# A change to a kernel

A Trainium2 kernel in Tile for eight cores. Each change is traced through the code before it is run; then its result is given, and at the end why.

## The inputs

From the reference program:

~~~python
D_MODEL = 1024
BATCH = 1
SEQ = 1024
DEPTH = 1
GRID_W = 64
CTX_LEN = 256
N_FOURIER_GROUPS = 4
FOURIER_GROUP_W = 128
FOURIER_W = N_FOURIER_GROUPS * FOURIER_GROUP_W
N_HEADS = 8
QK_NOPE = 64
QK_ROPE = 32
HEAD_QK = QK_NOPE + QK_ROPE
V_DIM = 64
Q_LORA = 256
KV_LORA = 128
MLA_W = N_HEADS * V_DIM
N_BRANCH = 2
D_FF = 4 * D_MODEL
D_IN = FOURIER_W + Q_LORA + KV_LORA + QK_ROPE + N_BRANCH * D_MODEL
ROPE_THETA = 10000.0
Q_BLOCK = 128
EPS = 1e-6
kernel_name = "hybrid_fourier_mla_dit_block"
_drawn_inputs = setup_float32
def setup_float32(seed: int = 0) -> dict:
    key = jax.random.key(0)
    ks = jax.random.split(key, 24)
    D, L = D_MODEL, DEPTH
    def w(k, shape, fan_in, mult=1.0):
        return jax.random.normal(k, shape, jnp.float32) * (mult * fan_in ** -0.5)
    def gain(k, shape):
        return 1.0 + 0.05 * jax.random.normal(k, shape, jnp.float32)
    return {
        "x": jax.random.normal(ks[0], (BATCH, SEQ, D), jnp.float32),
        "c": jax.random.normal(ks[1], (BATCH, D), jnp.float32),
        "ctx": jax.random.normal(ks[2], (BATCH, CTX_LEN, D), jnp.float32),
        "c_ctx": jax.random.normal(ks[3], (D,), jnp.float32),
        "ada_w": w(ks[4], (L, D, 6 * D), D, 0.5),
        "ada_b": 0.02 * jax.random.normal(ks[5], (L, 6 * D), jnp.float32),
        "norm1_g": gain(ks[6], (L, D)),
        "norm2_g": gain(ks[7], (L, D)),
        "w_in": w(ks[8], (L, D, D_IN), D),
        "b_gate": 0.02 * jax.random.normal(ks[9], (L, N_BRANCH * D), jnp.float32),
        "w_fourier": w(ks[10], (L, FOURIER_W, D), FOURIER_W),
        "q_norm_g": gain(ks[11], (L, Q_LORA)),
        "w_qb": w(ks[12], (L, Q_LORA, N_HEADS * HEAD_QK), Q_LORA),
        "kv_norm_g": gain(ks[13], (L, KV_LORA)),
        "w_kvb": w(ks[14], (L, KV_LORA, N_HEADS * (QK_NOPE + V_DIM)), KV_LORA),
        "q_gain": gain(ks[15], (L, HEAD_QK)),
        "k_gain": gain(ks[16], (L, HEAD_QK)),
        "w_mla_o": w(ks[17], (L, MLA_W, D), MLA_W),
        "w_out": w(ks[18], (L, D, D), D),
        "w_up": w(ks[19], (L, D, D_FF), D),
        "w_down": w(ks[20], (L, D_FF, D), D_FF),
    }
def setup_float32(seed=0):
    import zlib
    import numpy as np
    out = dict(_drawn_inputs(seed))
    spreads = {}
    factors = {'ctx': 8.0,
     'c_ctx': 6.662,
     'norm1_g': 7.972,
     'b_gate': 23.109,
     'q_norm_g': 8.0,
     'w_qb': 3.945,
     'kv_norm_g': 8.0,
     'q_gain': 8.0,
     'k_gain': 8.0,
     'norm2_g': 4.965}
    for name, (base, spread) in spreads.items():
        noise = np.random.default_rng([zlib.crc32(name.encode()), seed]).standard_normal(out[name].shape)
        drawn = base * np.exp(spread * noise) if base else spread * noise
        out[name] = __import__('jax').numpy.asarray(drawn.astype(out[name].dtype))
    for name, factor in factors.items():
        out[name] = (out[name] * factor).astype(out[name].dtype)
    return out
def setup_inputs():
    return {k: jnp.asarray(v).astype(jnp.bfloat16) for k, v in setup_float32(0).items()}
~~~

## The kernel

This version passes the check below. Parts that the changes do not touch are left out, as marked.

~~~python
import numpy as np
import ml_dtypes
import concourse.bass as bass
from concourse import mybir
BF = mybir.dt.bfloat16
F32 = mybir.dt.float32
F16 = mybir.dt.float16
ACTF = mybir.ActivationFunctionType
ALU = mybir.AluOpType
AX = mybir.AxisListType
CORES = ("core_a", "core_b", "hbm")
KB = 1024
def input_shard_spec():
    return {
        "x": (None, CORES, None),
        "ctx": (None, CORES, None),
        "c": (None, CORES),
        "c_ctx": (CORES,),
# ... lines 19 to 24 stand in the diff
    row, col = (n // 64).astype(np.float32), (n % 64).astype(np.float32)
    freqs = (10000.0 ** (-np.arange(8, dtype=np.float32) / 8)).astype(np.float32)
    ar, ac = row[:, None] * freqs[None], col[:, None] * freqs[None]
    ang = np.concatenate([ar, ar, ac, ac], axis=-1)
    return np.cos(ang).astype(np.float32), np.sin(ang).astype(np.float32)
def constants():
    cos, sin = rope_tables()
    sgn = np.array([-1.0] * 8 + [1.0] * 8 + [-1.0] * 8 + [1.0] * 8, np.float32)
    ktab = np.concatenate([cos, sin * sgn], axis=1)
    xr = np.ones((128, 16), np.float32)
    yc = np.ones((128, 64), np.float32)
    rows, cols = np.arange(16) * 64, np.arange(64)
# ... lines 37 to 53 left out
    ident = np.eye(128)
# ... lines 55 to 60 left out
    ch = np.concatenate([ident, np.cos(t2), -np.sin(t2), comb], axis=1)
# ... lines 62 to 67 left out
def _block(tc, nc, ins, outs):
# ... lines 69 to 75 left out
    PE, ACT, DVE, POOL, SP = nc.tensor, nc.scalar, nc.vector, nc.gpsimd, nc.sync
    SYNC = mybir.DependencyInfo(mybir.DependencyClass.Sync, mybir.DependencyReason.DATA)
    MUL, ADD, MAX, MIN = ALU.mult, ALU.add, ALU.max, ALU.min
    with (
        tc.sbuf_pool(name="arena", bufs=1) as arena,
        tc.sbuf_pool(name="shared", bufs=1) as shp,
        tc.sbuf_pool(name="misc", bufs=1) as mp,
        tc.psum_pool(name="ps", bufs=1) as psp,
    ):
# ... lines 85 to 94 stand in the diff
        ada2 = at([128, 4096], BF, "ada2", 64)
        w_qkv = at([128, 8, 416], BF, "w_qkv", 72)
# ... lines 97 to 105 left out
        ZT = at([128, 4, 256], F16, "ZT", 108)
# ... lines 107 to 112 left out
        table = at([128, 16, 64], F32, "table", 124)
        hT = at([128, 8, 160], F16, "hT", 128)
# ... lines 115 to 121 stand in the diff
        ya = at([128, 8, 128], BF, "ya", 145)
        yT = at([128, 8, 128], BF, "yT", 147)
        attT = at([128, 4, 128], F16, "attT", 149)
        rls = [at([128, 512], BF, f"rl{i}", 150 + i) for i in range(2)]
        oss = [at([128, 256], BF, f"os{i}", 152 + 0.5 * i) for i in range(2)]
        rs2 = at([128, 128], F32, "rs2", 153)
        h2as = [at([128, 128], F32, f"h2a{i}", 153.5 + 0.5 * i) for i in range(2)]
        oTs = [at([128, 128], BF, f"oT{i}", 154.5 + 0.25 * i) for i in range(2)]
        xf = at([128, 4096], BF, "xf", 155)
        xq = at([128, 2048], BF, "xq", 163)
        xk = at([128, 2560], BF, "xk", 167)
# ... lines 133 to 141 stand in the diff
        cb = mp.tile([128, 512], BF, name="cb")
        ident, nident, ones, sel = (cb[:, 128 * i : 128 * i + 128] for i in range(4))
# ... lines 144 to 154 left out
        def wload(out, in_, depth=3):
            d = SP.dma_start(out=out, in_=in_)
            if len(loads) >= depth:
                tc.add_manual_dep(d.ins, loads[-depth].ins.name, SYNC, reason="prefetch depth")
            loads.append(d)
# ... lines 160 to 172 left out
        eps = mp.tile([128, 4], F32, name="eps")
# ... lines 174 to 181 left out
        sc = mp.tile([32, 224], F16, name="sc")
        kT = mp.tile([97, 1280], F16, name="kT")
        qT = mp.tile([97, 1024], F16, name="qT")
# ... lines 185 to 188 left out
        DVE.memset(sc[:, 160:192], 0.0)
        DVE.memset(snk[96:128, 160:320], 0.0)
        DVE.memset(kT[96:97, :], 1.0)
# ... lines 192 to 199 stand in the diff
                inc = cc.remote_dma_broadcast_einops(dst, src, remote_sem=sem[s], repeat=pat)
                cc.wait_inc(sem[s], inc, acquire=[dst])
            POOL.dma_start(out=vecA[0:48, :], in_=rows(ins["ada_b"][0]))
            POOL.dma_start(out=vecA[48:56, :], in_=rows(ins["norm1_g"][0]))
            POOL.dma_start(out=vecs[83:84, 0:96], in_=ins["k_gain"][0:1, :])
            POOL.dma_start(out=vecs[82:83, :], in_=rows(ins["kv_norm_g"][0]))
            POOL.dma_start(out=vecs[80:82, :], in_=rows(ins["q_norm_g"][0]))
            POOL.dma_start(out=vecs[96:97, 0:96], in_=ins["q_gain"][0:1, :])
            POOL.dma_start(out=vecs[64:80, :], in_=rows(ins["b_gate"][0]))
            POOL.dma_start(out=vecs[0:8, :], in_=rows(ins["norm2_g"][0]))
# ... lines 210 to 230 left out
            for i in range(4):
                wload(ada2[:, 1024 * i : 1024 * i + 1024], ins["ada_w"][0][:, 2048 + 1024 * i : 3072 + 1024 * i])
            load_g(3)
            for i in range(4):
                wload(w_mo[:, i : i + 1, :], wm_d[:, i : i + 1, :])
            for i in range(8):
                wload(w_out[:, i : i + 1, :], wo_d[:, i : i + 1, :])
            wu_d, wd_d = kpn(ins["w_up"][0]), kpn(ins["w_down"][0])
            ce = mp.tile([128, 2], F32, name="ce")
            csl = mp.tile([128, 2], F16, name="csl")
            ACT.activation(out=ce[:], in_=csil[:], func=ACTF.Exp, scale=-1.0)
# ... lines 242 to 248 stand in the diff
            DVE.tensor_copy(out=mp1[:], in_=mps1[:, 0:32])
            gather(mp1a[:], mp1[:], 0)
            ssc = mp.tile([32, 1], F32, name="ssc")
            def rstd(out, bias, **kw):
                ACT.activation(out=out, in_=out, func=ACTF.Ln, bias=bias)
                ACT.activation(out=out, in_=out, func=ACTF.Exp, scale=-0.5)
            ACT.activation(out=junk1[:], in_=x_sb[:], func=ACTF.Square, scale=1.0 / 32.0, accum_out=ss1[:, 0:1])
            rstd(ss1[:, 0:1], eps[:, 0:1])
            ACT.activation(out=junk1[0:32, :], in_=ctx_sb[:], func=ACTF.Square, scale=1.0 / 32.0, accum_out=ssc[:])
            rstd(ssc[:], eps[0:32, 0:1])
            DVE.tensor_scalar(out=xn[:], in0=x_sb[:], scalar1=ss1[:, 0:1], scalar2=None, op0=MUL)
            warm = ps("warm", "s")
# ... lines 261 to 267 stand in the diff
            DVE.tensor_copy(out=vTA[:], in_=vpa[:, 0:56])
            xT = mp.tile([128, 8, 128], BF, name="xT")
# ... lines 270 to 276 stand in the diff
            b1 = mp.tile([128, 8, 2], F32, name="b1")
            a1 = mp.tile([128, 8, 2], F32, name="a1")
            DVE.tensor_tensor(out=a1[:], in0=m1v[:, 8:16, :], in1=vTA[:, 8:16].unsqueeze(2).broadcast_to([128, 8, 2]), op=ADD)
            DVE.scalar_tensor_tensor(out=a1[:], in0=a1[:], scalar=1.0, in1=vTA[:, 48:56].unsqueeze(2).broadcast_to([128, 8, 2]), op0=ADD, op1=MUL)
            DVE.tensor_tensor(out=b1[:], in0=m1v[:, 0:8, :], in1=vTA[:, 0:8].unsqueeze(2).broadcast_to([128, 8, 2]), op=ADD)
            for k in range(8):
# ... lines 283 to 289 stand in the diff
                PE.transpose(tpc[:, 32 * k : 32 * k + 32], ctxn[:, 128 * k : 128 * k + 128], idh[0:32, 0:32])
            for k in range(8):
                pq_mm(k)
            for k in range(8):
                ACT.activation(out=hT[:, k, 128:160], in_=tpc[:, 32 * k : 32 * k + 32], func=ACTF.Identity, scale=a1[:, k, 1:2], bias=b1[:, k, 1:2])
# ... lines 295 to 297 left out
                    DVE.tensor_copy(out=vecs[96:97, o : o + 8], in_=vecs[96:97, i : i + 8])
# ... lines 299 to 310 stand in the diff
            ACT.activation(out=junk[:, 0:128], in_=pq[:, 256:384], func=ACTF.Square, scale=float(128 ** -0.5), accum_out=ss2[:, 1:2])
            ACT.activation(out=junk[:, 0:256], in_=pq[:, 0:256], func=ACTF.Square, scale=1.0 / 16.0, accum_out=ss2[:, 0:1])
            ACT.activation(out=junk[0:32, 0:128], in_=pc[0:32, 0:128], func=ACTF.Square, scale=float(128 ** -0.5), accum_out=ss2[0:32, 2:3])
            ACT.activation(out=ss2[:], in_=ss2[:], func=ACTF.Ln, bias=eps[:, 0:1])
            ACT.activation(out=ss2[:], in_=ss2[:], func=ACTF.Exp, scale=-0.5)
            kv4 = "p (a h e) -> p a h e"
            kgs = kgp[:, 0:32].rearrange(kv4, a=2, h=2)
            kgd = kgb[:, 32:64].rearrange(kv4, a=2, h=2)
            DVE.tensor_copy(out=kgb[:, 0:32], in_=kgp[:, 0:32])
# ... lines 320 to 342 left out
            ACT.copy(out=snk[0:96, 160:320], in_=tk[0:96, 160:320])
            DVE.tensor_scalar(out=snk[:, 0:160], in0=tk[:, 0:160], scalar1=vT[:, 82:83], scalar2=None, op0=MUL)
            gather(gk, snk[:], 1)
# ... lines 346 to 348 left out
            for k in range(2):
                DVE.tensor_scalar(out=snq[:, 128 * k : 128 * k + 128], in0=tq[:, 128 * k : 128 * k + 128], scalar1=vT[:, 80 + k : 81 + k], scalar2=None, op0=MUL)
            gather(gq, snq[:], 2)
            pf = ps("pf", "s")
            for k in range(8):
# ... lines 354 to 360 stand in the diff
            nb = mp.tile([128, 16], F32, name="nb")
            gates = mp.tile([128, 16, 128], BF, name="gates")
            DVE.tensor_scalar(out=nb[:], in0=vT[:, 64:80], scalar1=-1.0, scalar2=None, op0=MUL)
            def gate_units(c, pg, o):
                def unit(j):
                    for k in range(8):
                        PE.matmul(
                            pg[:, o + 128 * j : o + 128 * j + 128],
                            lhsT=w_g[c][:, k, 128 * j : 128 * j + 128],
                            rhs=hT[:, k, 0:128],
                            start=(k == 0),
                            stop=(k == 7),
                        )
                return [lambda j=j: unit(j) for j in range(4)]
            def gate_copy(c, pg, o):
                DVE.tensor_copy(out=gt[c][:], in_=pg[:, o : o + 512].rearrange("p (j t) -> p j t", j=4))
            def gate_exp(c, pg=None, o=0):
                for j in range(4):
# ... lines 379 to 386 stand in the diff
                dst = wq[:, kk, 96:128].rearrange(kv4, a=2, h=2)
                DVE.tensor_copy(out=dst[:, :, 0, :], in_=src[:, :, 1, :])
                DVE.tensor_copy(out=dst[:, :, 1, :], in_=src[:, :, 0, :])
            DVE.tensor_tensor(out=vT[0:64, 96:97], in0=vT[0:64, 96:97], in1=vT[0:64, 83:84], op=MUL)
            qx = mp.tile([128, 16], F32, name="qx")
            DVE.tensor_scalar(out=qx[:], in0=qtab[:, 0:16], scalar1=vT[:, 96:97], scalar2=1.0 / 16.0, op0=MUL, op1=MUL)
            POOL.tensor_tensor(
                out=table[:],
                in0=qx[:].unsqueeze(2).broadcast_to([128, 16, 64]),
                in1=qtab[:, 16:80].unsqueeze(1).broadcast_to([128, 16, 64]),
                op=MUL,
# ... lines 398 to 400 left out
            def k_views(ch):
                if ch < 2:
# ... lines 403 to 416 stand in the diff
                DVE.tensor_tensor(out=sqs[ch][64:96, 0:n].rearrange("p (r t) -> p r t", r=r), in0=krw, in1=krw, op=MUL)
# ... lines 418 to 433 stand in the diff
                    PE.matmul(pv_[:, 64 * i : 64 * i + 64], lhsT=lhs, rhs=wkv[:, 64:128], start=True, stop=True)
# ... lines 435 to 448 stand in the diff
            def q_rs(ch):
                ACT.activation(out=rsT[ch][:], in_=lnT[ch][:], func=ACTF.Exp, scale=-0.5, bias=eps[:, 3:4])
            def q_tab(ch):
                DVE.tensor_tensor(out=U[ch][:], in0=qw[ch][:, 0:512], in1=tabf[:, 512 * ch : 512 * ch + 512], op=MUL)
            def q_pu(ch):
                pu.append(ps(f"pu{ch}", "t"))
                PE.matmul(pu[ch][0:96, :], lhsT=comb, rhs=U[ch][:], start=True, stop=True)
            def q_fin(ch):
                DVE.tensor_tensor(out=qT[0:96, 512 * ch : 512 * ch + 512], in0=pu[ch][0:96, :], in1=rsT[ch][0:96, :], op=MUL)
            fy = mp.tile([128, 4, 128], F16, name="fy")
            mf = mp.tile([128, 8, 128], BF, name="mf")
            def dft_unit(pz, h, g):
                gg = 2 * h + g
# ... lines 462 to 468 stand in the diff
                    PE.matmul(py[:, 128 * g : 128 * g + 128], lhsT=C128, rhs=ZT[:, g, 0:128], start=True, stop=False)
                    PE.matmul(py[:, 128 * g : 128 * g + 128], lhsT=nS128, rhs=ZT[:, g, 128:256], start=False, stop=True)
                return py
# ... lines 472 to 657 stand in the diff
                PE.transpose(ta[:, 128 * g : 128 * g + 128], attv[:, 128 * g : 128 * g + 128], idh)
            DVE.tensor_copy(out=attT[:], in_=ta[:, 0:512].rearrange("p (g t) -> p g t", g=4))
            for h in range(2):
# ... lines 661 to 665 left out
                DVE.tensor_tensor(out=ya[:, sl, :], in0=pao[:, 0:512].rearrange("p (j t) -> p j t", j=4), in1=gates[:, 8 + 4 * h : 12 + 4 * h, :], op=MUL)
                DVE.tensor_tensor(out=yT[:, sl, :], in0=ya[:, sl, :], in1=mf[:, sl, :], op=ADD)
            md2 = mp.tile([128, 32], F32, name="md2")
            DVE.tensor_reduce(out=md2[:], in_=mp2a[:].rearrange("p r j -> p j r"), axis=AX.X, op=ADD)
            DVE.tensor_tensor(out=md2[:], in0=md2[:], in1=vTA[:, 16:48], op=ADD)
# ... lines 671 to 677 stand in the diff
                    lhsT=w_out[:, k, 128 * j : 128 * j + 128],
# ... lines 679 to 681 left out
                    skip_group_check=True,
                )
# ... lines 684 to 690 stand in the diff
                        wo_mm(j, k)
                for j in (2 * jp, 2 * jp + 1):
                    DVE.scalar_tensor_tensor(out=x2T[:, j, :], in0=pxt[jp][:, 128 * (j % 2) : 128 * (j % 2) + 128], scalar=g1[:, j : j + 1], in1=xT[:, j, :], op0=MUL, op1=ADD)
                    ACT.activation(out=x2s[:, j, :], in_=x2T[:, j, :], func=ACTF.Square)
            for j in range(8):
                PE.matmul(pss[:, 0:128], lhsT=ones, rhs=x2s[:, j, :], start=(j == 0), stop=(j == 7))
            ACT.activation(out=rs2[:], in_=pss[:, 0:128], func=ACTF.Ln, scale=1.0 / 1024.0, bias=eps[:, 0:1])
            ACT.activation(out=rs2[:], in_=rs2[:], func=ACTF.Exp, scale=-0.5)
            for j in range(8):
# ... lines 700 to 751 stand in the diff
~~~

## The check

Each version is built for the chip and then run in the instruction-level simulator with its race detector on. The run must end, and the outputs must be finite and agree with the reference within bounds. A version can fail by a data race, a semaphore race, a deadlock, NaN or inf, wrong values, a read of memory that it has not written, or a refusal by the build. The simulator fills memory that was never written with NaN and refuses most reads of bytes that still belong to an earlier tile. Tile gives a tile its slot at its first write; tiles of one tag take their slots in the order in which the code first writes them, while other ready work may be reordered; a deadlock over slots is found when the kernel is built.

## Change 1, to the kernel above

~~~diff
--- before.py
+++ after.py
@@ -19,6 +19,8 @@
         "ada_w": (None, CORES, None),
         "w_qb": (None, None, CORES),
         "w_kvb": (None, None, CORES),
+        "w_up": (None, None, CORES),
+        "w_down": (None, CORES, None),
     }
 def rope_tables():
     n = np.arange(1024)
@@ -85,10 +87,11 @@
         def at(shape, dt, name, kb):
             return arena.tile(shape, dt, name=name, offset=int(kb * KB))
         def ps(name, tag, dt=F32):
-            cols = {"s": 1024, "t": 512, "c": 512, "v": 512}[tag]
-            bufs = {"s": 2, "t": 2, "c": 1, "v": 1}[tag]
-            return psp.tile([128, cols if dt == F32 else 2 * cols], dt, name=name, tag=tag, bufs=bufs)
-        w_g = [at([128, 8, 512], BF, f"w_g{i}", 8 * i) for i in range(4)]
+            bufs = {"s": 3, "t": 2, "f": 2, "v": 1}[tag]
+            return psp.tile([128, 512 if dt == F32 else 1024], dt, name=name, tag=tag, bufs=bufs)
+        wg01 = at([128, 8192], BF, "wg01", 0)
+        w_g = [wg01[:, 4096 * i : 4096 * i + 4096].rearrange("p (k n) -> p k n", k=8) for i in range(2)]
+        w_g += [at([128, 8, 512], BF, f"w_g{i}", 8 * i) for i in (2, 3)]
         w_fo = at([128, 4, 1024], BF, "w_fo", 32)
         w_mo = at([128, 4, 1024], BF, "w_mo", 40)
         w_out = at([128, 8, 1024], BF, "w_out", 48)
@@ -115,7 +118,8 @@
         x2s = at([128, 8, 128], BF, "x2s", 128)
         h2T = at([128, 8, 128], BF, "h2T", 130.5)
         gt = [at([128, 4, 128], F32, f"gt{i}", 133 + 2 * i) for i in range(4)]
-        uT = at([128, 32, 128], BF, "uT", 133)
+        uT = at([128, 4, 1024], BF, "uT", 133)
+        x2hl = [at([128, 8, 128], BF, f"x2hl{i}", 120 + 2 * i) for i in range(2)]
         v1 = [at([128, 512], F32, f"v1_{i}", 141 + 2 * i) for i in range(2)]
         x2T = at([128, 8, 128], F32, "x2T", 141)
         Pb = [at([128, 512], F16, f"P{i}", 145 + i) for i in range(4)]
@@ -133,9 +137,15 @@
         gf = xf[:].bitcast(F16).rearrange("p (r f) -> p r f", r=8)
         gq = xq[:].bitcast(F16).rearrange("p (r f) -> p r f", r=8)
         gk = xk[:].bitcast(F16).rearrange("p (r f) -> p r f", r=8)
-        og = [v.rearrange("p (r f) -> p r f", r=8) for v in (xf[:, 0:2048], xf[:, 2048:4096], xq[:], xk[:, 0:2048])]
-        w_up = [at([128, 8, 512], BF, f"w_up{i}", 64 + 8 * i) for i in range(8)]
-        w_dn = [at([128, 32, 256], BF, f"w_dn{i}", 16 * i) for i in range(4)]
+        w_up = at([128, 8, 512], BF, "w_up", 72)
+        w_dn = at([128, 4, 1024], BF, "w_dn", 80)
+        PIECES = [[0, 1], [2, 3], [4, 5], [6], [7]]
+        q4 = [xf[:, 0:2048], xf[:, 2048:4096], xq[:], xk[:, 0:2048]]
+        H = [v.rearrange("p (r f) -> p r f", r=8) for v in q4]
+        og = [v.rearrange("p (r f) -> p r f", r=8) for v in q4[0:3] + [xk[:, 0:1024], xk[:, 1024:2048]]]
+        po = [0, 2048, 4096, 6144, 7168, 8192]
+        RB = [wg01[:, po[q] : po[q + 1]].rearrange("p (r f) -> p r f", r=8) for q in range(5)]
+        SB = [at([128, 8, 128 * len(PIECES[q])], BF, f"SB{q}", 104 + po[q] / 512) for q in range(5)]
         mp1a = shp.tile([128, 8, 32], F32, name="mp1a")
         mp2a = shp.tile([128, 8, 32], F32, name="mp2a")
         gatt = shp.tile([128, 8, 64], F16, name="gatt")
@@ -192,8 +202,8 @@
         DVE.memset(V[:, :, 64:65], 1.0)
         with tc.collective(
             replica_groups=G,
-            shared_outs=[mp1a[:], mp2a[:], gatt[:], xf[:], xq[:], xk[:]],
-            sems=10,
+            shared_outs=[mp1a[:], mp2a[:], gatt[:], xf[:], xq[:], xk[:], wg01[:]],
+            sems=20,
         ) as cc:
             sem = list(cc.sems)
             def gather(dst, src, s, pat="R p f -> S p R f"):
@@ -242,7 +252,7 @@
             DVE.tensor_scalar(out=ce[:], in0=ce[:], scalar1=1.0, scalar2=None, op0=ADD)
             DVE.reciprocal(out=ce[:], in_=ce[:])
             DVE.tensor_tensor(out=csl[:], in0=ce[:], in1=csil[:], op=MUL)
-            mps1 = ps("mps1", "c")
+            mps1 = ps("mps1", "f")
             for j in range(16):
                 PE.matmul(mps1[:, 2 * j : 2 * j + 2], lhsT=ada1[:, 128 * j : 128 * j + 128], rhs=csl[:], start=True, stop=True)
             mp1 = mp.tile([128, 32], F32, name="mp1")
@@ -261,7 +271,7 @@
             def warm_pe(n):
                 for _ in range(n):
                     PE.matmul(warm[:, 0:480], lhsT=idh, rhs=chh[:], start=True, stop=True)
-            warm_pe(3)
+            warm_pe(4)
             vTA = mp.tile([128, 56], F32, name="vTA")
             vpa = ps("vpa", "v", BF)
             PE.transpose(vpa[:, 0:56], vecA[:], ident[0:56, 0:56])
@@ -270,7 +280,7 @@
             tp = ps("tp_xn", "t", F16)
             for k in range(8):
                 PE.transpose(tp[:, 128 * k : 128 * k + 128], xn[:, 128 * k : 128 * k + 128], idh)
-            warm_pe(1)
+            warm_pe(3)
             md1 = mp.tile([128, 32], F32, name="md1")
             DVE.tensor_reduce(out=md1[:], in_=mp1a[:].rearrange("p r j -> p j r"), axis=AX.X, op=ADD)
             m1v = md1[:].rearrange("p (j v) -> p j v", v=2)
@@ -283,7 +293,7 @@
                 DVE.tensor_scalar(out=hT[:, k, 0:128], in0=tp[:, 128 * k : 128 * k + 128], scalar1=a1[:, k, 0:1], scalar2=b1[:, k, 0:1], op0=MUL, op1=ADD)
             ACT.activation(out=ctxn[:], in_=ctx_sb[:], func=ACTF.Copy, scale=ssc[:, 0:1])
             tpc = ps("tp_cn", "s", F16)
-            pq = ps("pq", "t")
+            pq = ps("pq", "s")
             def pq_mm(k):
                 PE.matmul(pq[:, 0:416], lhsT=hT[:, k, 0:128], rhs=w_qkv[:, k, :], start=(k == 0), stop=(k == 7))
             for k in range(8):
@@ -299,12 +309,12 @@
             vT = mp.tile([128, 97], F32, name="vT")
             kgb = mp.tile([128, 64], F32, name="kgb")
             ktg = mp.tile([128, 64], F32, name="ktg")
-            pc = ps("pc", "c")
+            pc = ps("pc", "t")
             for k in range(8):
                 PE.matmul(pc[0:32, 0:160], lhsT=hT[:, k, 128:160], rhs=w_qkv[:, k, 256:416], start=(k == 0), stop=(k == 7))
             vps = ps("vps", "v", BF)
             PE.transpose(vps[:, 0:97], vecs[:], ident[0:97, 0:97])
-            kgp = ps("kgp", "s")
+            kgp = ps("kgp", "f")
             PE.matmul(kgp[:, 0:32], lhsT=sel[0:97, :], rhs=vecs[:, 64:96], start=True, stop=True)
             DVE.tensor_copy(out=vT[:], in_=vps[:, 0:97])
             junk = mp.tile([128, 256], BF, name="junk")
@@ -354,7 +364,7 @@
                 PE.matmul(pf[:, 0:512], lhsT=hT[:, k, 0:128], rhs=w_f[:, k, :], start=(k == 0), stop=(k == 7))
             ACT.copy(out=snf[:], in_=pf[:, 0:512])
             gather(gf, snf[:], 3)
-            tx = ps("tp_x", "c", BF)
+            tx = ps("tp_x", "f", BF)
             for k in range(8):
                 PE.transpose(tx[:, 128 * k : 128 * k + 128], x_sb[:, 128 * k : 128 * k + 128], ident)
             ACT.copy(out=xT[:], in_=tx[:, 0:1024].rearrange("p (k t) -> p k t", k=8))
@@ -379,8 +389,9 @@
                     src = gt[c][:, j, :] if pg is None else pg[:, o + 128 * j : o + 128 * j + 128]
                     ACT.activation(out=gt[c][:, j, :], in_=src, func=ACTF.Exp, scale=-1.0, bias=nb[:, 4 * c + j : 4 * c + j + 1])
                 (POOL if c < 3 else DVE).tensor_scalar(out=gt[c][:], in0=gt[c][:], scalar1=1e18, scalar2=1.0, op0=MIN, op1=ADD)
-            def gate_fin(c):
+            def gate_ln(c):
                 ACT.activation(out=gt[c][:], in_=gt[c][:], func=ACTF.Ln)
+            def gate_sg(c):
                 ACT.activation(out=gates[:, 4 * c : 4 * c + 4, :], in_=gt[c][:], func=ACTF.Exp, scale=-1.0)
             for kk in range(2):
                 src = wq[:, kk, 64:96].rearrange(kv4, a=2, h=2)
@@ -403,14 +414,14 @@
                     r0 = 4 * ch
                     return 512, 4, gk[:, r0 : r0 + 4, 0:128], gk[64:96, r0 : r0 + 4, 160:288], gk[0:32, r0 : r0 + 4, 160:288]
                 return 256, 8, gk[:, :, 128:160], gk[64:96, :, 288:320], gk[0:32, :, 288:320]
-            kw = []
+            kw, ks = [], []
             sqs = sqT + [mp.tile([128, 256], BF, name="sqT2")]
             lnk = lnT + [v1[0]]
             rsk = rsT + [v1[1]]
             sqq = [mp.tile([128, 512], BF, name="sqq0"), sqT[0]]
             def k_mm(ch):
                 n, r, kvv, krr, krw = k_views(ch)
-                w = ps(f"kw{ch}", "s" if ch < 2 else "c")
+                w = ps(f"kw{ch}", "s")
                 kw.append(w)
                 PE.matmul(w[0:64, 0:n], lhsT=wkv[:, 0:64], rhs=kvv, start=True, stop=True)
                 PE.matmul(w[64:96, 0:n], lhsT=idh[64:96, 64:96], rhs=krr, start=True, stop=True, tile_position=(64, 64))
@@ -418,16 +429,19 @@
                 ACT.activation(out=sqs[ch][0:64, 0:n], in_=w[0:64, 0:n], func=ACTF.Square)
             def k_ss(ch):
                 n = k_views(ch)[0]
-                PE.matmul(kw[ch][0:96, n : 2 * n], lhsT=ones[0:96, 0:96], rhs=sqs[ch][0:96, 0:n], start=True, stop=True)
+                ks.append(ps(f"ks{ch}", "t") if ch < 2 else kw[ch])
+                o = 0 if ch < 2 else 256
+                ks[ch] = ks[ch][0:96, o : o + n]
+                PE.matmul(ks[ch], lhsT=ones[0:96, 0:96], rhs=sqs[ch][0:96, 0:n], start=True, stop=True)
             def k_ln(ch):
                 n = k_views(ch)[0]
-                ACT.activation(out=lnk[ch][0:96, 0:n], in_=kw[ch][0:96, n : 2 * n], func=ACTF.Ln, bias=eps[0:96, 1:2])
+                ACT.activation(out=lnk[ch][0:96, 0:n], in_=ks[ch], func=ACTF.Ln, bias=eps[0:96, 1:2])
             def k_rs(ch):
                 n = k_views(ch)[0]
                 ACT.activation(out=rsk[ch][0:96, 0:n], in_=lnk[ch][0:96, 0:n], func=ACTF.Exp, scale=-0.5, bias=eps[0:96, 2:3])
                 DVE.tensor_tensor(out=kT[0:96, 512 * ch : 512 * ch + n], in0=kw[ch][0:96, 0:n], in1=rsk[ch][0:96, 0:n], op=MUL)
             def v_mm(h):
-                pv_ = ps(f"pv_{h}", "t")
+                pv_ = ps(f"pv_{h}", "f")
                 for i in range(5):
                     kt = 5 * h + i
                     lhs = gk[:, kt, 0:128] if kt < 8 else kvc[:, 128 * (kt - 8) : 128 * (kt - 8) + 128]
@@ -435,14 +449,14 @@
                 DVE.tensor_copy(out=V[:, 5 * h : 5 * h + 5, 0:64], in_=pv_[:, 0:320].rearrange("p (k d) -> p k d", k=5))
             qw, qs, pu = [], [], []
             def q_mm(ch):
-                w = ps(f"qw{ch}", "sv"[ch])
+                w = ps(f"qw{ch}", "v")
                 qw.append(w)
-                qs.append(ps(f"qs{ch}", "t")[:, 0:512] if ch else w[:, 512:1024])
                 for kk in range(2):
                     PE.matmul(w[:, 0:512], lhsT=wq[:, kk, :], rhs=gq[:, 4 * ch : 4 * ch + 4, 128 * kk : 128 * kk + 128], start=(kk == 0), stop=(kk == 1))
             def q_sq(ch):
                 ACT.activation(out=sqq[ch][0:96, :], in_=qw[ch][0:96, 0:512], func=ACTF.Square)
             def q_ss(ch):
+                qs.append(ps(f"qs{ch}", "t")[:])
                 PE.matmul(qs[ch], lhsT=ones[0:96, :], rhs=sqq[ch][0:96, :], start=True, stop=True)
             def q_ln(ch):
                 ACT.activation(out=lnT[ch][:], in_=qs[ch], func=ACTF.Ln, bias=eps[:, 1:2])
@@ -462,7 +476,7 @@
                 for r in range(8):
                     PE.matmul(pz[:, 256 * g : 256 * g + 256], lhsT=gf[:, r, 128 * gg : 128 * gg + 128], rhs=CS[:, r, :], start=(r == 0), stop=(r == 7))
             def dft_out(pz, h):
-                ACT.copy(out=ZT[:, 2 * h : 2 * h + 2, :], in_=pz[:].rearrange("p (g t) -> p g t", g=2))
+                DVE.tensor_copy(out=ZT[:, 2 * h : 2 * h + 2, :], in_=pz[:].rearrange("p (g t) -> p g t", g=2))
             def dft2(tag):
                 py = ps("py", tag)
                 for g in range(4):
@@ -472,186 +486,188 @@
             def dft2_out(py):
                 ACT.activation(out=fy[:], in_=py[:, 0:512].rearrange("p (g t) -> p g t", g=4), func=ACTF.Copy, scale=float((1024 * 128) ** -0.5))
             DVE.tensor_copy(out=kvc[:].rearrange("p (r t) -> p r t", r=8), in_=gk[:, :, 128:160])
-            pg0 = ps("pg0", "v")
+            pg0 = ps("pg0", "f")
             g0u = gate_units(0, pg0, 0)
-            g0u[0]()
             k_mm(0)
             k_mm(1)
             k_mm(2)
+            g0u[0]()
             k_ss(0)
             k_ss(1)
             k_ln(0)
             k_ln(1)
+            g0u[1]()
+            q_mm(0)
+            q_sq(0)
             k_rs(0)
-            v_mm(0)
-            g0u[1]()
             k_ss(2)
-            q_mm(0)
+            k_rs(1)
+            q_ss(0)
+            q_tab(0)
+            q_ln(0)
+            k_ln(2)
+            q_rs(0)
+            k_rs(2)
             g0u[2]()
-            k_rs(1)
-            q_sq(0)
-            k_ln(2)
-            k_rs(2)
-            q_ss(0)
-            q_ln(0)
-            q_tab(0)
             g0u[3]()
-            gate_copy(0, pg0, 0)
             q_pu(0)
-            q_rs(0)
-            v_mm(1)
             q_mm(1)
             q_fin(0)
             q_sq(1)
+            gate_copy(0, pg0, 0)
             atts = mp.tile([128, 8, 64], F16, name="atts")
-            mx, mb = {}, {}
-            pcx = {}
-            def scores_ctx(pair):
-                pc_ = ps(f"scx{pair}", "c")
-                m = mx[pair] = mp.tile([128, 2, 2], F32, name=f"mx{pair}", tag="mx", bufs=2)
+            mx, mb, pvs = {}, {}, {}
+            def sc_ctx(pair):
+                c = ps(f"scx{pair}", "s")
+                m = mx[pair] = mp.tile([128, 2, 3], F32, name=f"mx{pair}", tag="mx", bufs=2)
                 for i in range(2):
                     qt = 2 * pair + i
-                    PE.matmul(pc_[:, 256 * i : 256 * i + 256], lhsT=qT[0:96, 128 * qt : 128 * qt + 128], rhs=kT[0:96, 1024:1280], start=True, stop=True)
-                DVE.tensor_reduce(out=m[:, 1, :], in_=pc_[:].rearrange("p (i k) -> p i k", i=2), axis=AX.X, op=MAX)
-            def scores_x(pair, i):
+                    PE.matmul(c[:, 256 * i : 256 * i + 256], lhsT=qT[0:96, 128 * qt : 128 * qt + 128], rhs=kT[0:96, 1024:1280], start=True, stop=True)
+                DVE.tensor_reduce(out=m[:, :, 2], in_=c[:].rearrange("p (i k) -> p i k", i=2), axis=AX.X, op=MAX)
+            def sc_x(pair, i, h):
                 qt = 2 * pair + i
-                s = ps(f"sc{qt}", "s")
-                for hfx in range(2):
-                    PE.matmul(s[:, 512 * hfx : 512 * hfx + 512], lhsT=qT[0:96, 128 * qt : 128 * qt + 128], rhs=kT[0:96, 512 * hfx : 512 * hfx + 512], start=True, stop=True)
-                m = mx[pair]
-                DVE.tensor_reduce(out=m[:, 0, i : i + 1], in_=s[:], axis=AX.X, op=MAX)
-                if i == 1:
-                    b = mb[pair] = mp.tile([128, 2], BF, name=f"mb{pair}", tag="mb", bufs=2)
-                    DVE.tensor_tensor(out=b[:], in0=m[:, 0, :], in1=m[:, 1, :], op=MAX)
+                t = ps(f"sc{qt}_{h}", "s")
+                PE.matmul(t[:], lhsT=qT[0:96, 128 * qt : 128 * qt + 128], rhs=kT[0:96, 512 * h : 512 * h + 512], start=True, stop=True)
+                DVE.tensor_reduce(out=mx[pair][:, i, h : h + 1], in_=t[:], axis=AX.X, op=MAX)
+            def sc_max(pair):
+                b = mb[pair] = mp.tile([128, 2], BF, name=f"mb{pair}", tag="mb", bufs=2)
+                DVE.tensor_reduce(out=b[:], in_=mx[pair][:], axis=AX.X, op=MAX)
+            def sc_part(pair, n):
+                if n == 0:
+                    sc_ctx(pair)
+                else:
+                    sc_x(pair, (n - 1) // 2, (n - 1) % 2)
+                if n == 4:
+                    sc_max(pair)
             def maxrow(pair):
                 pr = ps(f"pr{pair}", "t")
                 for i in range(2):
                     PE.matmul(pr[96:97, 128 * i : 128 * i + 128], lhsT=mb[pair][:, i : i + 1], rhs=nident, start=True, stop=True)
                 ACT.copy(out=qT[96:97, 256 * pair : 256 * pair + 256], in_=pr[96:97, 0:256])
-            pvs = {}
-            def st_exp(pair, kk):
+            def st_exp(n):
+                pair, kk = n // 5, n % 5
                 t = ps(f"st{pair}_{kk}", "t")
                 for i in range(2):
                     kt = 2 * kk + i
                     PE.matmul(t[:, 256 * i : 256 * i + 256], lhsT=kT[0:97, 128 * kt : 128 * kt + 128], rhs=qT[0:97, 256 * pair : 256 * pair + 256], start=True, stop=True)
-                ACT.activation(out=Pb[(5 * pair + kk) % 4][:], in_=t[:], func=ACTF.Exp)
-            def pv_mm(pair, kk):
+                ACT.activation(out=Pb[n % 4][:], in_=t[:], func=ACTF.Exp)
+            def pv_mm(n):
+                pair, kk = n // 5, n % 5
                 if kk == 0:
                     pvs[pair] = ps(f"pv{pair}", "v")
-                pv = pvs[pair]
-                P = Pb[(5 * pair + kk) % 4]
                 for i in range(2):
                     for j in range(2):
                         PE.matmul(
-                            pv[:, 65 * j : 65 * j + 65],
-                            lhsT=P[:, 256 * i + 128 * j : 256 * i + 128 * j + 128],
+                            pvs[pair][:, 65 * j : 65 * j + 65],
+                            lhsT=Pb[n % 4][:, 256 * i + 128 * j : 256 * i + 128 * j + 128],
                             rhs=V[:, 2 * kk + i, :],
                             start=(kk == 0 and i == 0 and j == 0),
                             stop=(kk == 4 and i == 1 and j == 1),
                             skip_group_check=True,
                         )
             def normalise(pair):
-                pvv = pvs[pair][:, 0:130].rearrange("p (j d) -> p j d", j=2)
+                pvc = mp.tile([128, 2, 65], F32, name=f"pvc{pair}", tag="pvc", bufs=2)
+                ACT.copy(out=pvc[:], in_=pvs[pair][:, 0:130].rearrange("p (j d) -> p j d", j=2))
                 rec = mp.tile([128, 2], F32, name=f"rec{pair}", tag="rec", bufs=2)
-                DVE.reciprocal(out=rec[:], in_=pvv[:, :, 64])
-                DVE.tensor_tensor(out=atts[:, 2 * pair : 2 * pair + 2, :], in0=pvv[:, :, 0:64], in1=rec[:].unsqueeze(2).broadcast_to([128, 2, 64]), op=MUL)
-            def values(pair, fill):
-                nxt = pair + 2
-                st_exp(pair, 0)
-                st_exp(pair, 1)
-                if nxt < 4:
-                    scores_ctx(nxt)
-                st_exp(pair, 2)
-                pv_mm(pair, 0)
-                st_exp(pair, 3)
-                pv_mm(pair, 1)
-                if nxt < 4:
-                    scores_x(nxt, 0)
-                st_exp(pair, 4)
-                pv_mm(pair, 2)
-                for f in fill[0:1]:
-                    f()
-                pv_mm(pair, 3)
-                if nxt < 4:
-                    scores_x(nxt, 1)
-                pv_mm(pair, 4)
-                for f in fill[1:]:
-                    f()
+                DVE.reciprocal(out=rec[:], in_=pvc[:, :, 64])
+                DVE.tensor_tensor(out=atts[:, 2 * pair : 2 * pair + 2, :], in0=pvc[:, :, 0:64], in1=rec[:].unsqueeze(2).broadcast_to([128, 2, 64]), op=MUL)
             mp2 = mp.tile([128, 32], F32, name="mp2")
+            bank = {}
             def mod2_mm():
-                mps2 = ps("mps2", "c")
+                bank["m2"] = ps("mps2", "f")
                 for j in range(32):
-                    PE.matmul(mps2[:, j : j + 1], lhsT=ada2[:, 128 * j : 128 * j + 128], rhs=csl[:, 0:1], start=True, stop=True)
-                DVE.tensor_copy(out=mp2[:], in_=mps2[:, 0:32])
+                    PE.matmul(bank["m2"][:, j : j + 1], lhsT=ada2[:, 128 * j : 128 * j + 128], rhs=csl[:, 0:1], start=True, stop=True)
+            def mod2_out():
+                DVE.tensor_copy(out=mp2[:], in_=bank["m2"][:, 0:32])
                 gather(mp2a[:], mp2[:], 4)
-            scores_ctx(0)
-            scores_x(0, 0)
+            def g_unit(c, j):
+                if j == 0:
+                    bank[c] = ps(f"pg{c}", "f")
+                gate_units(c, bank[c], 0)[j]()
+            def z_unit(h, g):
+                if g == 0:
+                    bank["z", h] = ps(f"pz{h}", "f")
+                dft_unit(bank["z", h], h, g)
+            def py_unit():
+                bank["y"] = dft2("f")
+            def pfo_unit(h, half):
+                if half == 0:
+                    bank["fo", h] = ps(f"pfo{h}", "f")
+                for j in (2 * half, 2 * half + 1):
+                    for g in range(4):
+                        PE.matmul(bank["fo", h][:, 128 * j : 128 * j + 128], lhsT=w_fo[:, g, 512 * h + 128 * j : 512 * h + 128 * j + 128], rhs=fy[:, g, :], start=(g == 0), stop=(g == 3))
+            def mf_out(h):
+                DVE.tensor_tensor(out=mf[:, 4 * h : 4 * h + 4, :], in0=bank["fo", h][:].rearrange("p (j t) -> p j t", j=4), in1=gates[:, 4 * h : 4 * h + 4, :], op=MUL)
+            def g_fill(c):
+                f = [(lambda j=j: g_unit(c, j), []) for j in range(3)]
+                return f + [(lambda: g_unit(c, 3), [lambda: gate_exp(c, bank[c], 0), None, lambda: gate_ln(c), lambda: gate_sg(c)])]
+            def z_fill(h):
+                return [(lambda: z_unit(h, 0), []), (lambda: z_unit(h, 1), [lambda: dft_out(bank["z", h], h)])]
+            fill = g_fill(1) + z_fill(0) + z_fill(1)
+            fill += g_fill(2)[0:2] + [(py_unit, [lambda: dft2_out(bank["y"])])] + g_fill(2)[2:4]
+            fill += [(mod2_mm, [mod2_out])] + g_fill(3)
+            for h in range(2):
+                fill += [(lambda h=h: pfo_unit(h, 0), []), (lambda h=h: pfo_unit(h, 1), [lambda h=h: mf_out(h)])]
+            posts = [lambda: gate_exp(0), None, lambda: gate_ln(0), lambda: gate_sg(0)]
+            def fill_pe(n):
+                for _ in range(n):
+                    if fill:
+                        f, p = fill.pop(0)
+                        f()
+                        posts.extend(p)
+            def fill_post():
+                if posts:
+                    p = posts.pop(0)
+                    if p is not None:
+                        p()
+            for n in range(3):
+                sc_part(0, n)
             q_ss(1)
             q_ln(1)
             q_rs(1)
+            v_mm(0)
+            for n in range(3, 5):
+                sc_part(0, n)
             q_tab(1)
-            scores_x(0, 1)
-            pg1 = ps("pg1", "t")
-            g1u = gate_units(1, pg1, 0)
-            g1u[0]()
+            fill_post()
+            fill_pe(1)
             q_pu(1)
-            g1u[1]()
+            sc_part(1, 0)
+            sc_part(1, 1)
+            fill_pe(1)
+            maxrow(0)
+            v_mm(1)
+            sc_part(1, 2)
             q_fin(1)
-            scores_ctx(1)
-            scores_x(1, 0)
-            g1u[2]()
-            g1u[3]()
-            gate_exp(1, pg1, 0)
-            maxrow(0)
-            scores_x(1, 1)
-            pz0 = ps("pz0", "v")
-            dft_unit(pz0, 0, 0)
-            dft_unit(pz0, 0, 1)
-            dft_out(pz0, 0)
-            values(0, [])
-            normalise(0)
-            maxrow(1)
-            gate_exp(0)
-            values(1, [])
-            normalise(1)
-            maxrow(2)
-            gate_fin(1)
-            gate_fin(0)
-            pg2 = ps("pg2", "s")
-            g2u = gate_units(2, pg2, 0)
-            pg3 = ps("pg3", "s")
-            g3u = gate_units(3, pg3, 0)
-            pz1 = ps("pz1", "c")
-            g2u[0]()
-            values(2, [lambda: dft_unit(pz1, 1, 0), lambda: dft_unit(pz1, 1, 1)])
-            normalise(2)
-            maxrow(3)
-            g2u[1]()
-            g2u[2]()
-            g2u[3]()
-            dft_out(pz1, 1)
-            gate_exp(2, pg2, 0)
-            values(3, [g3u[0], g3u[1]])
-            mod2_mm()
-            normalise(3)
+            st_exp(0)
+            st_exp(1)
+            sc_part(1, 3)
+            fill_pe(1)
+            sc_part(1, 4)
+            for n in range(20):
+                pair, kk = n // 5, n % 5
+                if kk == 2 and pair < 3:
+                    maxrow(pair + 1)
+                if n + 2 < 20:
+                    st_exp(n + 2)
+                if pair + 2 < 4:
+                    sc_part(pair + 2, kk)
+                fill_pe(1)
+                pv_mm(n)
+                if kk == 4:
+                    normalise(pair)
+                if n > 0:
+                    fill_post()
             inc = cc.remote_dma_broadcast_einops(gatt[:], atts[:], remote_sem=sem[5], rearrange="R p S f -> S p R f")
             cc.wait_inc(sem[5], inc, acquire=[gatt[:]])
-            for c in [1, 2, 3, 0, 4, 5, 6, 7]:
-                for i in range(4):
-                    wload(w_up[c][:, 2 * i : 2 * i + 2, :], wu_d[:, 2 * i : 2 * i + 2, 512 * c : 512 * c + 512])
-            g3u[2]()
-            g3u[3]()
-            py = dft2("t")
-            dft2_out(py)
-            gate_exp(3, pg3, 0)
-            gate_fin(2)
-            gate_fin(3)
-            for h in range(2):
-                pfo = ps(f"pfo{h}", "cv"[h])
-                for j in range(4):
-                    for g in range(4):
-                        PE.matmul(pfo[:, 128 * j : 128 * j + 128], lhsT=w_fo[:, g, 512 * h + 128 * j : 512 * h + 128 * j + 128], rhs=fy[:, g, :], start=(g == 0), stop=(g == 3))
-                DVE.tensor_tensor(out=mf[:, 4 * h : 4 * h + 4, :], in0=pfo[:].rearrange("p (j t) -> p j t", j=4), in1=gates[:, 4 * h : 4 * h + 4, :], op=MUL)
+            while fill or posts:
+                fill_pe(1)
+                fill_post()
+                fill_post()
+            for i in range(4):
+                wload(w_up[:, 2 * i : 2 * i + 2, :], wu_d[:, 2 * i : 2 * i + 2, :])
+            for i in range(4):
+                wload(w_dn[:, i : i + 1, :], wd_d[:, i : i + 1, :])
             ta = ps("ta", "t", F16)
             attv = gatt[:].rearrange("p h d -> p (h d)")
             for g in range(4):
@@ -671,7 +687,7 @@
             g1, b2, g2 = md2[:, 0:8], md2[:, 8:16], md2[:, 24:32]
             a2 = mp.tile([128, 8], F32, name="a2")
             DVE.scalar_tensor_tensor(out=a2[:], in0=md2[:, 16:24], scalar=1.0, in1=vT[:, 0:8], op0=ADD, op1=MUL)
-            pxt = [ps(f"px{i}", "sscv"[i]) for i in range(4)]
+            pxt = [ps(f"px{i}", "sssv"[i]) for i in range(4)]
             def wo_mm(j, k):
                 PE.matmul(
                     pxt[j // 2][:, 128 * (j % 2) : 128 * (j % 2) + 128],
@@ -684,7 +700,7 @@
             for k in range(4):
                 for j in range(8):
                     wo_mm(j, k)
-            pss = ps("pss", "t")
+            pss = ps("pss", "f")
             for jp in range(4):
                 for j in (2 * jp, 2 * jp + 1):
                     for k in range(4, 8):
@@ -700,52 +716,54 @@
                 h2a = h2as[j % 2]
                 DVE.scalar_tensor_tensor(out=h2a[:], in0=x2T[:, j, :], scalar=a2[:, j : j + 1], in1=rs2[:], op0=MUL, op1=MUL)
                 ACT.activation(out=h2T[:, j, :], in_=h2a[:], func=ACTF.Identity, bias=b2[:, j : j + 1])
-            for q in range(4):
-                for i in range(8):
-                    wload(w_dn[q][:, 4 * i : 4 * i + 4, :], wd_d[:, 4 * i : 4 * i + 4, 256 * q : 256 * q + 256])
-            for i, c in enumerate([1, 2, 3, 0, 4, 5, 6, 7]):
-                pu = ps(f"pup{i}", "t")
-                for a in range(32):
-                    f, k = (a % 4, a // 4) if i == 0 else (a // 8, a % 8)
-                    PE.matmul(
-                        pu[:, 128 * f : 128 * f + 128],
-                        lhsT=w_up[c][:, k, 128 * f : 128 * f + 128],
-                        rhs=h2T[:, k, :],
-                        start=(a == 0 if i == 0 else k == 0),
-                        stop=(a == 31 if i == 0 else k == 7),
-                        skip_group_check=(i == 0),
-                    )
-                rl = rls[i % 2]
-                ACT.activation(out=rl[:], in_=pu[:], func=ACTF.Relu)
-                rl3 = rl[:].rearrange("p (f t) -> p f t", f=4)
-                DVE.tensor_tensor(out=uT[:, 4 * c : 4 * c + 4, :], in0=rl3, in1=rl3, op=MUL)
+                if j % 2 == 1:
+                    gather(H[j // 2], h2T[:, j - 1 : j + 1, :].rearrange("p j t -> p (j t)"), 6 + j // 2)
+            POOL.tensor_copy(out=x2hl[0][:], in_=x2T[:])
+            POOL.tensor_tensor(out=x2hl[1][:], in0=x2T[:], in1=x2hl[0][:], op=ALU.subtract)
+            acc = [ps(f"up{i}", "sssttvff"[i]) for i in range(8)]
+            for i in range(4):
+                for idx in range(8):
+                    h, f = idx // 4, idx % 4
+                    for kk in range(2):
+                        PE.matmul(
+                            acc[idx][:],
+                            lhsT=w_up[:, 2 * i + kk, 128 * f : 128 * f + 128],
+                            rhs=H[i][:, 4 * h : 4 * h + 4, 128 * kk : 128 * kk + 128],
+                            start=(i == 0 and kk == 0),
+                            stop=(i == 3 and kk == 1),
+                        )
+                    if i == 3:
+                        rl = rls[idx % 2]
+                        ACT.activation(out=rl[:], in_=acc[idx][:], func=ACTF.Relu)
+                        DVE.tensor_tensor(out=uT[:, f, 512 * h : 512 * h + 512], in0=rl[:], in1=rl[:], op=MUL)
+            def down(q):
+                for jj, j in enumerate(PIECES[q]):
+                    for h in range(2):
+                        pd = ps(f"pd{j}_{h}", "s")
+                        for f in range(4):
+                            PE.matmul(pd[:], lhsT=w_dn[:, f, 128 * j : 128 * j + 128], rhs=uT[:, f, 512 * h : 512 * h + 512], start=(f == 0), stop=(f == 3))
+                        dst = SB[q][:, 4 * h : 4 * h + 4, 128 * jj : 128 * jj + 128]
+                        src = pd[:].rearrange("p (r t) -> p r t", r=4)
+                        if h == 0:
+                            ACT.activation(out=dst, in_=src, func=ACTF.Copy, scale=g2[:, j : j + 1])
+                        else:
+                            DVE.tensor_scalar(out=dst, in0=src, scalar1=g2[:, j : j + 1], scalar2=None, op0=MUL)
+                inc = cc.remote_dma_broadcast_einops(RB[q], SB[q][:], remote_sem=sem[10 + q], rearrange="R p S f -> S p R f")
+                cc.wait_inc(sem[10 + q], inc, acquire=[RB[q]])
             out_v = outs[0][0].rearrange("(r p) d -> p r d", p=128)
-            pend = []
-            def flush():
-                q = pend.pop(0)
-                for jj in range(2):
-                    to = ps(f"to{q}{jj}", "t", BF)
-                    PE.transpose(to[:, 0:128], oTs[jj][:], ident)
-                    ACT.copy(out=oss[q % 2][:, 128 * jj : 128 * jj + 128], in_=to[:, 0:128])
-                gather(og[q], oss[q % 2][:], 6 + q)
-                SP.dma_start(out=out_v[:, :, 256 * q : 256 * q + 256], in_=og[q])
-            for q in range(4):
-                pd = ps(f"pd{q}", "s")
-                for k in range(32):
-                    if k == 8 and pend:
-                        flush()
-                    for jj in range(2):
-                        PE.matmul(
-                            pd[:, 128 * jj : 128 * jj + 128],
-                            lhsT=w_dn[q][:, k, 128 * jj : 128 * jj + 128],
-                            rhs=uT[:, k, :],
-                            start=(k == 0 and jj == 0),
-                            stop=(k == 31 and jj == 1),
-                            skip_group_check=True,
-                        )
-                for jj in range(2):
-                    j = 2 * q + jj
-                    DVE.scalar_tensor_tensor(out=oTs[jj][:], in0=pd[:, 128 * jj : 128 * jj + 128], scalar=g2[:, j : j + 1], in1=x2T[:, j, :], op0=MUL, op1=ADD)
-                pend.append(q)
-                if q == 3:
-                    flush()
+            def total(q):
+                w = 128 * len(PIECES[q])
+                t = ps(f"po{q}", "t")
+                for jj, j in enumerate(PIECES[q]):
+                    srcs = [x2hl[0][:, j, :], x2hl[1][:, j, :]] + [RB[q][:, r, 128 * jj : 128 * jj + 128] for r in range(8)]
+                    for i, src in enumerate(srcs):
+                        PE.matmul(t[:, 128 * jj : 128 * jj + 128], lhsT=src, rhs=ident, start=(i == 0), stop=(i == 9))
+                ACT.copy(out=oss[q % 2][:, 0:w], in_=t[:, 0:w])
+                gather(og[q], oss[q % 2][:, 0:w], 15 + q)
+                SP.dma_start(out=out_v[:, :, 128 * PIECES[q][0] : 128 * PIECES[q][0] + w], in_=og[q])
+            for q in range(5):
+                down(q)
+                if q in (1, 2, 3):
+                    total(q - 1)
+            total(3)
+            total(4)
~~~

### Trace

1. The diff in order.
- Spec: `w_up` is sharded on columns and `w_down` on rows, so each core holds 512 of the 4096 hidden units.
- `ps`: tags become s 3, t 2, f 2, v 1, each one bank wide. `w_g[0:2]` become views of `wg01`.
- Arena: `uT` [128, 4, 1024], `x2hl` at 120, `w_up` at 72, `w_dn` at 80, `H`, `og`, `RB`, and `SB` from 104.
- Collective: `wg01` is shared and `sems=20`.
- Tags move: `mps1`, `kgp`, `tx`, `pg0` and `pv_` to f, `pq` to s, `pc` to t, `kw2` to s, `qw` to v. New tiles `ks0`, `ks1`.
- `warm_pe` counts rise. `gate_fin` splits in two. `dft_out` goes to DVE.
- Attention: scores are split by halves, and side work runs from the lists `fill` and `posts`.
- The tail exchanges `h2T`, computes up and down shards, exchanges partial sums, and totals them on PE.

2. PSUM space. 3 + 2 + 2 + 1 = 8 banks of 2 KiB. An F32 tile of 512 columns and a 2-byte tile of 1024 columns each fill 2048 bytes. The total is exactly the 8 banks of a partition.

3. Early f tiles. `mps1`, `kgp` and `tx` have readers traced in place. `pg0` is read by `gate_copy(0, pg0, 0)` before the score phase, and `pv_0` is read by the copy inside `v_mm`. So when `pg1` starts, a slot is available.

4. k and q chains. `ks.append(ps(f"ks{ch}", "t") if ch < 2 else kw[ch])`, then `ks[2]` is columns 256:512 of `kw2`, which is 256 wide plus 256: it fits one bank. `kw0..2` take the three s slots, and each `k_rs` is traced before `sc_part(0, 0)` needs one. `q_ss(0)` takes t after `k_ln(0)` has read `ks0`. `qw1` reuses v after `q_tab(0)` has read `qw0`. All closed by printed readers.

5. Are the deferred posts traced before the fills that read their results? Index `fill`: 0–3 are gate 1, 4–5 are `z_unit(0, ·)`, 6–7 are `z_unit(1, ·)`, 8–9 are gate 2 units 0 and 1, 10 is `py_unit`, 11–12 are gate 2 units 2 and 3, 13 is `mod2_mm`, 14–17 are gate 3, 18–21 are `pfo_unit`. `posts` starts as exp0, None, ln0, sg0.

6. Before the loop there are one `fill_post()` (exp0) and three `fill_pe(1)` (0, 1, 2). In the loop, `fill_pe(1)` runs each trip and `fill_post()` only `if n > 0`, after it.
- n=0: fill 3 appends exp1, None, ln1, sg1. No post.
- n=1: fill 4; pops None.
- n=2: fill 5 appends `dft_out` 0; pops ln0.
- n=3: fill 6; pops sg0.
- n=4: fill 7 appends `dft_out` 1; pops exp1.
- n=5: fill 8; pops None. n=6: fill 9; pops ln1.
- n=7: fill 10, `py_unit`; then pops sg1.
- n=8 and n=9: `dft_out` 0 and 1.
So `py_unit` is traced one and two trips ahead of the writes of the memory it reads.

7. Is there another writer of `ZT`? `dft2` reads `rhs=ZT[:, g, 0:128]` and `rhs=ZT[:, g, 128:256]` for g = 0..3. The printed writer is `DVE.tensor_copy(out=ZT[:, 2 * h : 2 * h + 2, :], ...)` in `dft_out`. The kernel before called both `dft_out`s ahead of `dft2("t")`. The `None` entries in `posts` cost a trip each and are part of the lag. Program order now puts the reads first, so the relation recorded is write-after-read: each `dft_out` waits for the `py` matmuls.

8. What happens to the f slots under that relation? Two slots, first writes in code order: `pg1`, `pv_1`, `pz0`, `pz1`, `pg2`, `py`. `pv_1` is released by its copy, and `pz0` takes that slot. `pg1` is released by exp1, and `pz1` takes the other. `pg2` then needs `pz0` or `pz1` to be released, and their only readers are `dft_out` 0 and 1. Those write `ZT[:, 0:2]` and `ZT[:, 2:4]`, which the `py` matmuls for g = 0, 1 and g = 2, 3 read earlier in program order. `py` cannot be first written before `pg2`. The cycle is `pg2` → `dft_out` → `py` → `pg2`. Reordering of other ready work cannot open it, since both f slots are held by z tiles.

9. Could it show otherwise? If a read of a tile with no write before it were refused while tracing, or if `py` did run, the fault would be a read of unwritten or stale bytes at `ZT`. Either way the Fourier branch is broken; the slot cycle stands in the build, ahead of simulation.

10. The later posts. `dft2_out` pops at n=10 and fill 18 (`pfo_unit`) comes at n=15, so `fy` is written first. sg0 at n=3 and sg1 at n=7 precede `mf_out`. `mod2_out` at n=15 precedes `md2`. Only `py_unit` is ahead of its input.

11. Tail. Semaphores: gathers 0–4, `gatt` 5, `H` 6–9, `RB` 10–14, outputs 15–19: 20 in all, each used once. `SB` spans 104 to 120 KiB (4+4+4+2+2) and `x2hl` spans 120 to 124. `acc` takes `"sssttvff"`, matching 3, 2, 1, 2 slots. POOL operands `x2T` and `x2hl` are SBUF, so the rule that GpSimd cannot touch PSUM, as the Trainium skill's PSUM page states, is kept. `total` starts and stops each column range before the next, so one group is open in a bank at a time.

12. Weighing. The misordered `py_unit` is certain on every schedule, since it is fixed by trace order. The first symptom expected is the slot cycle on tag f, found at build; an uninitialised read of `ZT` is the alternative form of the same fault. The forecast is a deadlock.

Verdict before the run: it deadlocks (chance of passing: 4 in 100).

### Result

The version deadlocked.

~~~text
concourse.bass_interp.DeadlockException: Deadlock detected!
Tile pz1_734 (needed by I-735, InstMatmult from kernel.py::477) is waiting for a slot of tag 'f' of pool 'ps' (bufs=2); all of that tag's slots are held by pg1_595, pz0_690.
If the tiles on a line above must be live at the same time, raise bufs= for their tag or give some of them another tag.
Core 0, ins I-736, InstMatmult from kernel.py::477 deadlocked waiting for instruction I-735, InstMatmult from kernel.py::477 to start in instruction I-736
Core 0, ins I-737, InstMatmult from kernel.py::477 deadlocked waiting for instruction I-736, InstMatmult from kernel.py::477 to start in instruction I-737
Core 0, ins I-743, InstMatmult from kernel.py::560 deadlocked waiting for instruction I-742, InstMatmult from kernel.py::477 to start in instruction I-743
Core 0, ins I-744, InstMatmult from kernel.py::560 deadlocked waiting for instruction I-743, InstMatmult from kernel.py::560 to start in instruction I-744
Core 0, ins I-745, InstMatmult from kernel.py::560 deadlocked waiting for instruction I-743, InstMatmult from kernels/tile_own_b
~~~

## Trying a fix

The message stops at `pz1_734`, not at step 8's `pg2`: both f slots are held by `pg1_595` and `pz0_690`. By step 6's count `z_unit(1, 0)`, the first write of `pz1`, is traced at n=3, but `gate_exp(1, ...)`, the reader of `pg1`, at n=4, behind `st_exp(6)`, and `dft_out` 0 at n=8. I-736, I-737 and I-743 each wait for an earlier matmul to start, so later PE work, including that of `st_exp(6)`, queues behind I-735, and the exp behind it on ACT. The message's last line is cut. The single first-in list `posts` sets this off: it also leaves `pg2` and `py` behind late readers and `py_unit` ahead of `ZT`. A repair can trace each bank's reader before the bank is needed. Putting only that reader first mends all these places; the Ln and sigmoid steps stay queued.

~~~diff
--- before.py
+++ after.py
@@ -615,5 +615,6 @@
                         f, p = fill.pop(0)
                         f()
-                        posts.extend(p)
+                        posts[:0] = p[:1]
+                        posts.extend(p[1:])
             def fill_post():
                 if posts:
~~~

Recounted, exp1 runs at n=1, `dft_out` 0 and 1 at n=2 and n=4, `py_unit` and `dft2_out` at n=7, exp2 at n=9, `mod2_out` at n=10 and exp3 at n=14, each ahead of the next f tile that needs its slot. sg0 at n=6 and sg1 at n=12 precede `mf_out` at n=16 and n=18. What remains is the new tail, never simulated so far: arena overlaps in left-out lines, and remote writes into `xf`, `xq`, `xk` and `wg01`. Chance of passing: 82 in 100.

The patched version passed the check.

The run confirms that the slot cycle on `f` is gone and that no further fault stood behind it for the check; the patched version was not run on a chip. The patch cures the fault. Except for exp1, which still comes one trip after its unit, it gives up the trips between a unit's last matmul and its bank's reader, and the queued `gate_ln` and `gate_sg` come later: those of gate 1 move from n=6 and n=7 to n=11 and n=12. The cause states the wait on ACT as fact, though the printed message shows PE waits only; it is likely. The `py_unit` reordering was not run alone.

## Why change 1 failed

The deciding rule is that a slot frees only after all its tile's readers, while tiles of one tag are first written in code order. The order of first writes is among the facts given with the check, and the message shows both slots still held by tiles whose readers are traced later. So a reader that a dependency or its engine's fixed order holds behind work that depends on the next tile's writer can never free the slot that this writer needs.

The kernel before was protected by placement: it called `gate_exp(1, pg1, 0)` right after `g1u[3]()`, and each `dft_out` right after its own units or before `dft2("t")`.

On a chip. The build stops while the instructions are being ordered, so no program exists and nothing reaches a chip.

The trace in hindsight. The forecast of a deadlock was right, but by a wrong cause. The trace blamed `pg2` and `py`; the message stops earlier, at `pz1`.

Step 8 is false in "`pg1` is released by exp1, and `pz1` takes the other": by step 6's own count that release comes one trip too late. Its "both f slots are held by z tiles" is false too, since the message names one gate tile and one z tile. Its chain "`pg2` → `dft_out` → `py` → `pg2`" is never reached.

The misorder in steps 6 and 7 is real by recount, but no run shows it failing. The patched version lacks it: `dft_out` 0 and 1 are traced at n=2 and n=4, before `py_unit` at n=7.

Step 9's alternative, a read of unwritten `ZT`, was not seen in any run.

To carry over. When side work is split into a list of PSUM-filling units and a separate delayed list of reads, place both by trip number and check that no slot's last reader stands behind work that waits for the next tile of that tag that needs the slot, starting from the earliest reuse. Tracing the reader before that tile's first write is the simple way to make sure of it.
